# A change to a kernel

A Trainium2 kernel in raw Bass. Each change is traced through the code before it is run; then its result is given, and at the end why.

## The inputs

From the reference program:

~~~python
D_MODEL = 1024
BATCH = 1
SEQ = 256
DEPTH = 2
DEC_BATCH = 8
DEC_SEQ = 4
PAST_LEN = 2048
PAGE_SIZE = 128
N_BRANCH = 4
BRANCH_WIDTH = D_MODEL // N_BRANCH
EPS = 1e-6
GLA_HEADS = 4
GLA_HEAD_K = BRANCH_WIDTH // GLA_HEADS // 2
GLA_HEAD_V = BRANCH_WIDTH // GLA_HEADS
GLA_GATE_RANK = 16
GLA_GATE_TAU = 16.0
GLA_CHUNK = 32
MLA_HEADS = 4
MLA_NOPE_DIM = 64
MLA_ROPE_DIM = 32
MLA_V_DIM = BRANCH_WIDTH // MLA_HEADS
MLA_Q_LORA = 256
MLA_KV_LORA = 128
ROPE_THETA = 10000.0
Q_BLOCK = 128
RWKV_HEADS = 4
RWKV_HEAD = BRANCH_WIDTH // RWKV_HEADS
RWKV_DECAY_LORA = 64
RWKV_A_LORA = 64
RWKV_GATE_LORA = 128
RWKV_LN_EPS = 64e-5
MLSTM_HEADS = 4
MLSTM_HEAD_QK = BRANCH_WIDTH // MLSTM_HEADS
MLSTM_HEAD_V = BRANCH_WIDTH // MLSTM_HEADS
MLSTM_CHUNK = 64
MEM_LEN = 256
CA_HEADS = 4
CA_HEAD_DIM = D_MODEL // CA_HEADS
D_FF = 2816
CONV_W = 3
GLA_SIZES = (GLA_HEADS * GLA_HEAD_K, GLA_HEADS * GLA_HEAD_K, GLA_HEADS * GLA_HEAD_V, GLA_GATE_RANK, GLA_HEADS * GLA_HEAD_V)
~~~

The reference program's inputs, by name, type and shape:

~~~text
x_prompt: float32 [1, 256, 1024]
x_sample: float32 [8, 4, 1024]
mem_prompt: float32 [1, 256, 1024]
cache_ckv: float32 [2, 160, 128, 128]
cache_kpe: float32 [2, 160, 128, 32]
page_table: int32 [8, 16]
cache_mem_k: float32 [2, 8, 256, 4, 256]
cache_mem_v: float32 [2, 8, 256, 4, 256]
state_gla: float32 [2, 8, 4, 32, 64]
state_rwkv: float32 [2, 8, 4, 64, 64]
state_rwkv_shift: float32 [2, 8, 1024]
state_mlstm_c: float32 [2, 8, 4, 64, 64]
state_mlstm_n: float32 [2, 8, 4, 64]
state_mlstm_m: float32 [2, 8, 4]
state_conv: float32 [2, 8, 2, 2816]
norm_pre_mix: float32 [2, 1024]
norm_post_mix: float32 [2, 1024]
norm_pre_ca: float32 [2, 1024]
norm_post_ca: float32 [2, 1024]
norm_pre_ffn: float32 [2, 1024]
norm_post_ffn: float32 [2, 1024]
w_in: float32 [2, 1024, 7352]
gla_w_gate2: float32 [2, 16, 128]
gla_b_gate: float32 [2, 128]
gla_norm: float32 [2, 64]
mla_norm_q: float32 [2, 256]
mla_norm_kv: float32 [2, 128]
mla_w_uq: float32 [2, 256, 384]
mla_w_uk: float32 [2, 4, 128, 64]
mla_w_uv: float32 [2, 4, 128, 64]
rwkv_mu: float32 [2, 1024]
rwkv_w0: float32 [2, 256]
rwkv_w2: float32 [2, 64, 256]
rwkv_a0: float32 [2, 256]
rwkv_a2: float32 [2, 64, 256]
rwkv_g2: float32 [2, 128, 256]
rwkv_k_k: float32 [2, 256]
rwkv_k_a: float32 [2, 256]
rwkv_r_k: float32 [2, 4, 64]
rwkv_ln_w: float32 [2, 256]
rwkv_ln_b: float32 [2, 256]
mlstm_i_bias: float32 [2, 4]
mlstm_f_bias: float32 [2, 4]
mlstm_norm: float32 [2, 256]
w_branch: float32 [2, 4, 256, 1024]
w_out: float32 [2, 1024, 1024]
ca_norm_mem: float32 [2, 1024]
ca_w_q: float32 [2, 1024, 1024]
ca_w_k: float32 [2, 1024, 1024]
ca_w_v: float32 [2, 1024, 1024]
ca_w_o: float32 [2, 1024, 1024]
ffn_w_up: float32 [2, 1024, 5632]
ffn_conv_w: float32 [2, 3, 2816]
ffn_conv_b: float32 [2, 2816]
ffn_w_down: float32 [2, 2816, 1024]
~~~

## The kernel

This version passes the check below. Parts that the changes do not touch are left out, as marked.

~~~python
from contextlib import ExitStack
import numpy as np
import concourse.bass as bass
from concourse import mybir
F32 = mybir.dt.float32
I32 = mybir.dt.int32
ALU = mybir.AluOpType
ACT = mybir.ActivationFunctionType
AX = mybir.AxisListType
P = 128
D = 1024
KD = D // P
L = 2
TP, NB, TS = 256, 8, 4
# ... lines 15 to 30 left out
SCALE_MLA = 96.0 ** -0.5
# ... lines 32 to 76 left out
    tiles, at = [], 0
# ... lines 78 to 163 left out
for _n, _names in (
        (1, "halo first_scaled ca_ot"),
        (5, "gate_made"),
        (2, "ca_max ca_o ca_oc ca_p ca_pn ca_pt ca_ptc ca_s conv_halo mla_max mla_ol mla_olc mla_p mla_pn mla_pt mla_ptc mla_s"),
        (3, "rw_bg rw_bgc rw_pair rw_pairm"),
        (4, "ca_max_s ca_p_s ca_pn_s ca_pt_s ca_pts ml_b ml_e ml_s ml_w mla_max_s mla_maxt mla_nm mla_ols mla_os mla_ot mla_p_s mla_pt_s "
            "mla_pts mla_top mla_topt rw_st"),
# ... lines 171 to 185 left out
EACH.update({f"kv_full{b}": 16 * PAGES for b in range(NB)})
def program(nc, t_in, t_out):
    with ExitStack() as ctx:
        def sb(name, shape, dt=F32):
            return ctx.enter_context(nc.sbuf_tensor(name, shape, dt))
        sems = {}
        def S(name):
            name = SERIES.get(name, name)
            if name not in sems:
                sems[name] = ctx.enter_context(nc.semaphore(name))
            return sems[name]
        now = [0]
        def at(name, n=1):
            return S(name), n + PLACE.get(name, 0) + now[0] * EACH[SERIES.get(name, name)]
        def before(name, n=1):
            return S(name), n + PLACE.get(name, 0) + (now[0] - 1) * EACH[SERIES.get(name, name)]
        ring = sb("weight_ring", [P, RING, SLOT * P])
        con = sb("constants", [P, NCON])
        mat = sb("small_matrices", [P, NMAT])
        vec = sb("vectors", [P, L, NVEC])
        pages = sb("pages", [1, NB * PAGES], I32)
        X = sb("x_residual", [P, KD, N])
        H = sb("h_normed", [P, KD, N])
        O = sb("o_branches", [P, KD, N])
        SQ = sb("squares", [P, KD, N])
        PR = sb("projected", [P, RW, N])
        RE = sb("rwkv_projected", [P, 8, EXT])
        VT = sb("values_by_token", [P, 3, 512])
        RS = sb("rstd", [P, N])[:, :]
        r_hs = sb("rwkv_last_rows", [P, 8, NB])
        WORK = 18208
        L_WORK = 8640
        work = sb("work", [P, WORK])
        ps = ctx.enter_context(nc.psum_tensor("banks", [P, 8, 512], F32))
        def carve(word, *shape):
            n = int(np.prod(shape))
            assert word + n <= WORK, (word, n)
            a = work[:, word:word + n]
            if len(shape) == 2:
                a = a.rearrange("p (a b) -> p a b", a=shape[0])
            elif len(shape) == 3:
                a = a.rearrange("p (a b c) -> p a b c", a=shape[0], b=shape[1])
            return a, word + n
        def C(name, n=None, rows=P, r0=0):
            n = {"ident": P, "ones": P}.get(name, 1) if n is None else n
            return con[r0:r0 + rows, CON[name]:CON[name] + n]
        def V(name, j=0, rows=P):
            return vec[0:rows, now[0], VEC[name] + j:VEC[name] + j + 1]
        def M(name, a, b, r0=0, r1=P):
            return mat[r0:r1, MAT[name] + a:MAT[name] + b]
        ident = C("ident")
        eps, eps_r, one = C("eps"), C("eps_r"), C("one")
        slots = ring[:, :, :].rearrange("p a b -> p (a b)")
        sqf = SQ[:, :, :].rearrange("p a b -> p (a b)")
        of = O[:, :, :].rearrange("p a b -> p (a b)")
        def groups(tile, word, n):
            return [tile[:, w:w + GROUP].rearrange("p (i k) -> p i k", i=4) for w in range(word, word + n * GROUP, GROUP)]
        whole = groups(work, 0, 11)
        lent, o_half, first = groups(slots, 3 * SLOT * P, 3), groups(of, 4 * N, 1), groups(slots, 0, 4)
        kv = [whole[0:4], whole[4:8], lent + o_half, whole[8:11] + first[:1],
              whole[0:4], whole[4:8], whole[8:11] + o_half, first]
        def latents(b, j):
            return kv[b][j][:, :, 0:P]
        def turned(b, j):
            return kv[b][j][:, :, P:2 * P]
        def rotary(b, j):
# ... lines 252 to 257 stand in the diff
        g_t3, w0 = carve(w0, N)
        g_cum, w0 = carve(w0, N)
        g_eb, w0 = carve(w0, N)
        g_enb, w0 = carve(w0, N)
        g_ebe, w0 = carve(w0, N)
        g_q, w0 = carve(w0, N)
        g_k, w0 = carve(w0, N)
        g_ke, w0 = carve(w0, N)
        g_ktok, w0 = carve(w0, 3, P)
        g_att, w0 = carve(w0, 3, 512)
        g_vb = sqf[:, 0:4 * NB * 64].rearrange("p (h n) -> p h n", h=4)
        g_st, w0 = carve(w0, NCH + 1, 64)
        g_ra, w0 = carve(w0, 2, N)
        g_s0, w0 = carve(w0, NB, 64)
        g_s1, _ = carve(g0, NB, 64)
        m_cqn, w0 = carve(g0, 2, N)
        m_qn, w0 = carve(w0, 2, N)
        m_rr, w0 = carve(w0, 2, N)
        m_ta, w0 = carve(w0, N)
        m_tb, w0 = carve(w0, N)
        m_ck, w0 = carve(w0, N)
        m_cktok, w0 = carve(w0, 3, P)
        m_kp, w0 = carve(w0, N)
        m_qp, w0 = carve(w0, N)
        m_ql, w0 = carve(w0, 4, N)
        m_qz, w0 = carve(w0, NB // 2, 96)
        m_qpz, w0 = carve(w0, NB // 2, 288)
        m_sq, _ = carve(w0, 3, N)
        m_ol, w0 = carve(w0, 4, N)
        m_top, w0 = carve(w0, NB // 2)
        m_otop, m_end = carve(w0, NB // 2)
        m_p = [sqf[:, i * 1024:(i + 1) * 1024].rearrange("p (h s) -> p h s", h=4) for i in range(2)]
        m_pt, _ = carve(g0 + 768, 2, 4, P)
        m_mx, m_nm, m_sum, m_rec = ([sqf[:, 2048 + 8 * k + 4 * i:2052 + 8 * k + 4 * i] for i in range(2)] for k in range(4))
        m_ps = sqf[:, 0:512]
        m_pts = sqf[:, 512:1024].rearrange("p (i r) -> p i r", i=4)
        m_own = sqf[:, 1024:1024 + P]
        m_po = sqf[:, 1152:1152 + NS]
        m_selr = sqf[:, 1184:1216]
        m_sums = sqf[:, 1216:1218]
        m_recs = sqf[:, 1218:1219]
        m_tops = sqf[0:1, 1220:1220 + NS]
        m_row = sqf[0:1, 1252:1252 + P]
        m_pot = sqf[0:NS, 1380:1380 + P]
        m_os = sqf[:, 1508:1764]
        prf = PR[:, :, :].rearrange("p a b -> p (a b)")
        l_x, l_t = O[:, 2, :], O[:, 3, :]
        l_fe, l_ie, l_me = (prf[:, k * EXT:(k + 1) * EXT] for k in range(3))
        l_nm = l_fe[:, 0:N]
        l_b = prf[:, 3 * EXT:3 * EXT + N]
        L_WE, L_EM, L_WI, L_SO = 0, N, 2 * N, 2 * N + NS
        l_rows = prf[:, 3 * EXT + N:3 * EXT + N + 2 * N + NS + NB]
        assert 3 * EXT + 3 * N + NS + NB <= MIX1 * N
        l_g, w0 = carve(m_end, N)
        l_mo, w0 = carve(w0, 1 + NB)
        l_m0, w0 = carve(w0, NB)
        assert L_WORK + 8500 <= m_end
        w0 = L_WORK
        l_gw, w0 = carve(w0, 24)
        l_kw, w0 = carve(w0, 3, 256)
        l_w, w0 = carve(w0, 4, 416)
        l_vb, w0 = carve(w0, 2, NB * 64)
        l_c0, w0 = carve(w0, 2, NB * 64)
        l_n0, w0 = carve(w0, 2, NB)
        l_nq, w0 = carve(w0, 2, NS)
        l_so, w0 = carve(w0, 2, NB)
# ... lines 324 to 431 left out
        class Steps:
            def __init__(self, eng, chain):
                self.eng, self.chain, self.n = eng, chain, {}
            def __call__(self, ins, signal=None):
                name = SERIES.get(signal or self.chain, signal or self.chain)
                self.n[name] = self.n.get(name, 0) + 1
                own = self.n[name] - now[0] * EACH.get(name, 0)
                assert signal not in PLACE or 0 < own - PLACE[signal] <= TIMES[name], signal
# ... lines 440 to 454 left out
        with nc.Block() as block:
            @block.sync
            def _(sp):
                for k in range(KD):
                    sp.dma_start(X[:, k, :], t_in["x"][:, k, :]).then_inc(S(f"load_x{k}"), 16)
# ... lines 460 to 492 left out
                for k in range(KD):
                    sp.wait_ge(*at("post_ffn_done", k + 1))
                    sp.dma_start(t_out["y"][:, k, :], X[:, k, :]).then_inc(S("store_y"), 16)
# ... lines 496 to 583 left out
            def _(pe):
                for layer in range(L):
# ... lines 586 to 591 left out
                    def turn(out, in_):
                        k = in_.shape[0]
                        return nc.tensor.transpose(out, in_, ident[0:k, 0:k])
# ... lines 595 to 606 left out
                    def fill(blocks):
                        for i in range(filled[0], filled[0] + blocks):
                            (g, t), k = late[i // KD], i % KD
                            if k == 0:
                                bank_free(g)
                            slot_here(t[2] + k)
                            last = mm(ps[:, BANK[g], 0:N], block_of(t[2] + k), H[:, k, :], start=k == 0, stop=k == KD - 1)
                            if k == KD - 1:
                                last.then_inc(S("gemm_done"), 1)
                        filled[0] += blocks
# ... lines 617 to 641 left out
                    def mix(until):
                        for g, t, k in mixture[mixed[0]:until]:
                            d, n = t[1]
                            if k == 0:
                                bank_free(g)
                                if t[0] == "up" and d == 0 and n >= 2:
                                    pe.wait_ge(*at("ml_done" if n == 3 else "rw_done"))
                            slot_here(t[2] + k)
                            last = mm(ps[:, BANK[g], 0:N], block_of(t[2] + k), H[:, k, :] if t[0] == "gate" else O[:, 2 * n + k, :],
                                      start=k == 0, stop=k == t[3] - 1)
                            if k == t[3] - 1:
                                last.then_inc(S("gemm_done"), 1)
                        mixed[0] = until
# ... lines 655 to 708 left out
                    for i, (c0, n) in enumerate(TT):
                        last = turn(ps[0:n, 5, i * P:(i + 1) * P], g_ke[:, c0:c0 + n])
# ... lines 711 to 717 left out
                    fill(4)
# ... lines 719 to 732 left out
                    fill(8)
# ... lines 734 to 757 left out
                    fill(16)
                    pe.wait_ge(*at("mla_cq"))
                    for j in range(4):
                        for k in range(2):
                            last = mm(ps[:, 2 + j, 0:N], M("uq", k * 512 + j * P, k * 512 + (j + 1) * P), m_cqn[:, k, :],
                                      start=k == 0, stop=k == 1)
                    pe.wait_ge(*at("gla_done"))
                    pe.wait_ge(*at("mla_norm"))
                    for i, (c0, n) in enumerate(TT):
                        last = turn(ps[0:n, 0, i * P:(i + 1) * P], m_ck[:, c0:c0 + n])
                    last.then_inc(S("mla_q"), 1)
                    fill(8)
                    pe.wait_ge(*at("mla_qn"))
                    for h in range(4):
                        hb, hp = 64 * (h % 2), h // 2
                        last = put(ps[:, h, 0:N], M("uk", hp * P, (hp + 1) * P, hb, hb + 64), m_qn[hb:hb + 64, hp, :])
                    last.then_inc(S("mla_ql"), 1)
                    fill(4)
                    pe.wait_ge(*at("mla_qlc"))
                    for qt in range(2):
                        nk = (qt + 1) * P
                        q = slice(qt * P, (qt + 1) * P)
                        for odd in range(2):
                            if odd:
                                fence(last)
                            two = [(h, slice(32 * h, 32 * h + 32), ps[:, 2 * qt + h // 2, 256 * odd:256 * odd + nk])
                                   for h in (odd, 2 + odd)]
                            for h, r, out in two:
                                put(out, m_ql[:, h, q], m_ck[:, 0:nk])
                            for h, r, out in two:
                                last = add(out, m_qp[r, q], m_kp[r, 0:nk])
                        last.then_inc(S("mla_s"), 1)
                    fill(16)
                    for qt in range(2):
                        pe.wait_ge(*at("mla_pn", qt + 1))
                        for b in range(qt + 1):
                            for h in range(4):
                                last = turn(ps[:, 4 + b, h * P:(h + 1) * P], m_p[qt][:, h, b * P:(b + 1) * P])
                        last.then_inc(S("mla_pt"), 1)
                        fill(8)
                        pe.wait_ge(*at("mla_ptc", qt + 1))
                        for h in range(4):
                            for b in range(qt + 1):
                                last = mm(ps[:, qt, h * P:(h + 1) * P], m_cktok[:, b, :], m_pt[:, b, h, :],
                                          start=b == 0, stop=b == qt)
                        last.then_inc(S("mla_ol"), 1)
                        fill(4)
                    pe.wait_ge(*at("mla_qs"))
                    put(ps[:, 2, 0:P], ident, C("bias_own", P))
                    for b in range(NB):
                        g, f = b // 2, b % 2
                        add(ps[0:NS, 2, NS * g:NS * g + NS], m_qz[:, g, 32 * f:32 * f + 32], m_ck[:, TP:N])
                    for b in range(NB):
                        g, f = b // 2, b % 2
                        last = add(ps[0:NS, 2, NS * g:NS * g + NS], m_qpz[0:32, g, P * f:P * f + 32], m_kp[0:32, TP:N])
                    last.then_inc(S("mla_own"), 1)
                    def scores(b):
                        g, f = b // 2, b % 2
                        bank = S_BANK[g]
                        if b == 4:
                            pe.wait_ge(*at("mla_olc", 2))
                        pe.wait_ge(*at(f"kv_full{b}", 16 * PAGES))
                        out = [ps[32 * j:32 * j + 32, bank, :].rearrange("p (i k) -> p i k", i=4) for j in range(4)]
                        for j in range(4):
                            mm(out[j], m_qz[:, g, 32 * f:32 * f + 32], turned(b, j), start=f == 0, stop=True, skip_group_check=True)
                        for k in range(0, P, 32):
                            for j in range(4):
# ... lines 825 to 835 stand in the diff
                            turn(ps[:, 3, i * P:(i + 1) * P], m_ps[:, i * P:(i + 1) * P])
                        turn(ps[0:NS, 2, 2 * P:3 * P], m_po).then_inc(S("mla_pt_s"), 1)
                    def values(g):
                        pe.wait_ge(*at("mla_pts", g + 1))
                        put(ps[:, 2, 384:385], C("sum_own", P), m_sums[:, 0:1])
                        add(ps[:, 2, 384:385], C("sum_own", P), m_sums[:, 1:2])
                        for b in (2 * g, 2 * g + 1):
                            c = P + P * (b % 2)
                            for i in range(4):
                                for j in range(4):
                                    r = slice(32 * j, 32 * j + 32)
                                    mm(ps[r, 2, c:c + P], m_pts[:, i, r], latents(b, j)[:, i, :],
                                       start=i == 0 and b % 2 == 0, stop=True, skip_group_check=True)
                            last = add(ps[0:NS, 2, c:c + P], m_pot[:, 0:NS], m_cktok[0:NS, 2, :])
                            last.then_inc(S("mla_pv"), 1)
                    def outputs(g):
                        pe.wait_ge(*at("mla_os", g + 1))
                        for f in range(2):
                            last = put(ps[:, 2, 16 * f:16 * f + 16], m_os[:, P * f:P * f + P], m_selr[:, 16 * f:16 * f + 16])
                        last.then_inc(S("mla_ot"), 1)
                    scores(0)
                    scores(1)
                    fill(4)
                    maxima(0)
                    scores(2)
                    maxima_back(0)
# ... lines 862 to 903 stand in the diff
                    for h in range(4):
                        hb = 64 * (h % 2)
                        last = put(ps[hb:hb + 64, h // 2, 0:N], M("uv", h * 64, (h + 1) * 64), m_ol[:, h, :])
                    last.then_inc(S("mla_o"), 1)
                    pe.wait_ge(*at("ml_exp"))
                    read_done(pe, "late")
                    pe.wait_ge(*at("mla_done"))
                    for i, (c0, n) in enumerate(TT):
                        turn(ps[0:n, 0, i * 8:i * 8 + 4], l_g[0:4, c0:c0 + n])
                        turn(ps[0:n, 0, i * 8 + 4:i * 8 + 8], l_rows[0:4, L_WE + c0:L_WE + c0 + n])
                    for hp in range(2):
                        sel = C("sel_p", 2 * P, 4)[:, hp * P:(hp + 1) * P]
                        put(ps[:, 1 + hp, 0:N], sel, l_rows[0:4, L_EM:L_EM + N])
                        put(ps[:, 3, hp * NS:(hp + 1) * NS], sel, l_rows[0:4, L_WI:L_WI + NS])
                        put(ps[:, 3, 64 + hp * NB:64 + (hp + 1) * NB], sel, l_rows[0:4, L_SO:L_SO + NB])
                    for i, (c0, n) in enumerate(TT):
                        for hp in range(2):
                            c = i % 2 * 256 + hp * P
                            last = turn(ps[0:n, 4 + i // 2, c:c + P], PR[:, MK + hp, c0:c0 + n])
                    last.then_inc(S("ml_turned"), 1)
                    mix(20)
                    pe.wait_ge(*at("ml_k"))
                    for hp in range(2):
                        if hp:
                            pe.wait_ge(*at("ml_em"))
                        for h in (2 * hp, 2 * hp + 1):
                            bias = ps[:, (4, 5, 1, 2)[h], :]
                            sel = C("sel_h", 4 * P, 4)[:, h * P:(h + 1) * P]
                            put(bias[:, 0:128], ident, C("bias_m", 416)[:, 0:128])
                            add(bias[:, 256:416], ident, C("bias_m", 416)[:, 256:416])
                            add(bias[:, 0:256], sel, l_nm[0:4, 0:TP])
                            add(bias[:, 256:416], sel, l_nm[0:4, P:N]).then_inc(S("ml_b"), 1)
                        if hp:
                            mix(24)
                            pe.wait_ge(*at("ml_w", 2))
                        pair = [(ps[:, 3 * odd, :], PR[64 * odd:64 * odd + 64, MK + hp, :], PR[64 * odd:64 * odd + 64, MQ + hp, :])
                                for odd in range(2)]
                        for qk, k, q in pair:
                            put(qk[:, 0:256], k[:, 0:P], q[:, 0:TP])
                        for qk, k, q in pair:
                            put(qk[:, 256:384], k[:, P:TP], q[:, P:TP])
                        for qk, k, q in pair:
                            put(qk[0:NS, 384:416], k[:, TP:N], q[:, TP:N]).then_inc(S("ml_s"), 1)
                        mix(22 + 4 * hp)
                    pe.wait_ge(*at("ml_w", 4))
                    halves = [(h, slice(64 * (h % 2), 64 * (h % 2) + 64), h // 2) for h in range(4)]
                    def lhs(den, h, i, n):
                        return C("ones", 64, n) if den else VT[0:n, i, 256 + h * 64:256 + (h + 1) * 64]
                    sums = [(den, h, r, hp, ps[r, 3 * hp if den else 4 + hp, :]) for den in range(2) for h, r, hp in halves]
                    for den, h, r, hp, out in sums:
                        put(out[:, 0:P], lhs(den, h, 0, P), l_w[:, h, 0:P])
                    mix(26)
                    for den, h, r, hp, out in sums:
                        put(out[:, P:TP], lhs(den, h, 0, P), l_w[:, h, P:TP])
                    mix(28)
                    for den, h, r, hp, out in sums:
                        add(out[:, P:TP], lhs(den, h, 1, P), l_w[:, h, 256:384])
                    mix(30)
                    for den, h, r, hp, out in sums:
                        put(out[:, TP:N], lhs(den, h, 2, NS), l_w[0:NS, h, 384:416])
                    mix(32)
                    for b in range(NB):
                        if b % 2 == 0 and b:
                            mix(32 + b)
                        for den, h, r, hp, out in sums[:4]:
                            add(out[:, TP + b * TS:TP + (b + 1) * TS], l_c0[r, hp, b * 64:(b + 1) * 64],
# ... lines 970 to 1026 left out
                    def rw_pairs(i):
# ... lines 1028 to 1045 left out
                        for two, sources in enumerate(((r_al, r_kk), (r_cs, SQ[:, 4:6, :]))):
                            if i == 2 and two:
                                pe.wait_ge(*at("rw_tokc", 5))
                            for kind, src in enumerate(sources):
                                for hp in range(2):
                                    c = kind * 256 + hp * P
                                    last = turn(ps[0:n, RW_TOKENS[i][two], c:c + P], src[:, hp, t])
# ... lines 1053 to 1159 left out
                    for hp in range(2):
                        last = turn(ps[0:NS, 1, hp * P:(hp + 1) * P], r_x[2][:, hp, 0:NS])
# ... lines 1162 to 1212 left out
                    def mem_turns(g):
                        pe.wait_ge(*at("ca_pn_s", g + 1))
                        for b in (2 * g, 2 * g + 1):
                            for s in range(2):
                                c = b % 2 * 256 + s * P
                                last = turn(ps[:, 4 + g, c:c + P], c_ps[:, b, s * P:(s + 1) * P])
# ... lines 1219 to 1232 left out
                    for qt in range(2):
                        pe.wait_ge(*at("ca_pn", qt + 1))
                        for b in range(2):
                            for h in range(4):
                                last = turn(ps[:, 2 * qt + b, h * P:(h + 1) * P], c_p[qt][:, h, b * P:(b + 1) * P])
# ... lines 1238 to 1262 left out
                    for j in range(2):
                        last = turn(ps[:, 3, j * P:(j + 1) * P], c_po[:, j * P:(j + 1) * P])
# ... lines 1265 to 1274 left out
            def _(act):
# ... lines 1276 to 1279 left out
                for layer in range(L):
# ... lines 1281 to 1283 left out
                    def copy(out, in_, signal=None):
                        step(A(out, in_, ACT.Copy), signal)
# ... lines 1286 to 1321 left out
                    squares("pre_mix", X, H)
# ... lines 1323 to 1378 left out
                    for qt in range(2):
                        nk = (qt + 1) * P
                        wait("mla_max", qt + 1)
                        for h in range(4):
                            c = h % 2 * 256
                            step(A(m_p[qt][:, h, 0:nk], ps[:, 2 * qt + h // 2, c:c + nk], ACT.Exp, bias=m_nm[qt][:, h:h + 1],
                                   scale=SCALE_MLA, accum_out=m_sum[qt][:, h:h + 1]), "mla_p" if h == 3 else None)
                    for i in range(3):
                        late_out()
                    for qt in range(2):
# ... lines 1389 to 1393 left out
                        copy(m_ol[:, :, qt * P:(qt + 1) * P], ps[:, qt, :].rearrange("p (h t) -> p h t", h=4), "mla_olc")
                        late_out()
                    def exps(g):
                        wait("mla_nm", g + 1)
                        step(A(m_ps, ps[:, S_BANK[g], :], ACT.Exp, bias=m_top[:, g:g + 1], scale=SCALE_MLA, accum_out=m_sums[:, 0:1]))
                        step(A(m_po, m_own[:, NS * g:NS * g + NS], ACT.Exp, bias=m_top[:, g:g + 1], scale=SCALE_MLA,
# ... lines 1400 to 1552 left out
                    squares("pre_ca", X, H, after="post_mix_done")
# ... lines 1554 to 1586 left out
                    squares("pre_ffn", X, H, after="post_ca_done")
# ... lines 1588 to 1607 left out
            def _(dve):
                step = Steps(dve, "dve_step")
                for layer in range(L):
# ... lines 1611 to 1614 left out
                    def tt(out, a, b, op, signal=None):
                        step(v.tensor_tensor(out, a, b, op), signal)
                    def ts(out, a, s1, s2, op0, op1=None, signal=None):
                        if op1 is None:
                            step(v.tensor_scalar(out, a, s1, None, op0), signal)
                        else:
                            step(v.tensor_scalar(out, a, s1, s2, op0, op1), signal)
                    def stt(out, a, s, b, op0, op1, signal=None):
                        step(v.scalar_tensor_tensor(out, a, s, b, op0, op1), signal)
                    def copy(out, in_, signal=None):
                        step(v.tensor_copy(out, in_), signal)
                    def fill(out, value, signal=None):
                        step(v.memset(out, value), signal)
                    MUL, ADD, SUB, MAX, MIN = ALU.mult, ALU.add, ALU.subtract, ALU.max, ALU.min
# ... lines 1629 to 1640 left out
                    def residual(name):
# ... lines 1642 to 1645 left out
                        for k in range(KD):
                            tt(O[:, k, :], O[:, k, :], RS[:, :], MUL)
                            tt(X[:, k, :], X[:, k, :], O[:, k, :], ADD, name + "_done")
                    fill(RE[:, :, 0:1], 0.0)
# ... lines 1650 to 1660 left out
                    ts(g_t1, ps[:, 4, 0:N], V("gla_b"), None, ADD)
                    stt(g_t2, g_t1, -1.0, g_t1, MUL, MIN, "gla_abs")
                    wait("ml_f")
                    ts(l_x[0:4, :], ps[0:4, 5, 0:N], V("f_bias", 0, 4), None, ADD)
# ... lines 1665 to 1703 left out
                    tt(m_ta[0:32, :], PR[64:96, MIX1, :], C("cos", N, 32, 64), MUL)
                    tt(m_tb[0:32, :], PR[96:128, MIX1, :], C("sin", N, 32, 96), MUL)
                    tt(m_kp[0:32, :], m_ta[0:32, :], m_tb[0:32, :], ADD)
                    for r in (32, 64, 96):
                        copy(m_kp[r:r + 32, :], m_kp[0:32, :], "mla_norm" if r == 96 else None)
                    wait("mla_q")
                    copy(m_qn, ps[:, 2:4, 0:N])
                    tt(m_ta, ps[:, 4, 0:N], C("cos", N), MUL)
                    tt(m_tb, ps[:, 5, 0:N], C("sin", N), MUL)
                    tt(m_qp, m_ta, m_tb, ADD)
                    copy(m_cktok[:, 0:2, :], ps[:, 0, 0:2 * P].rearrange("p (a b) -> p a b", a=2))
                    copy(m_cktok[0:NS, 2, :], ps[0:NS, 0, 2 * P:3 * P], "mla_qn")
                    qpz = m_qpz.rearrange("p g (f z) -> p g f z", f=2)
                    qz = m_qz.rearrange("p g (f z) -> p g f z", f=2)
                    def pairs(ap):
                        return ap[:, TP:N].rearrange("p (g f t) -> p g f t", f=2, t=TS)
                    fill(m_qz, 0.0)
                    fill(m_qpz, 0.0)
                    for h in range(4):
                        copy(qpz[0:32, :, :, TS * h:TS * h + TS], pairs(m_qp[32 * h:32 * h + 32]))
                    for k in range(1, 4):
                        copy(qpz[32 * k:32 * k + 32, :, :, 32 * k:32 * k + 16], qpz[0:32, :, :, 0:16])
                    wait("mla_qlc")
                    for h in range(4):
                        copy(qz[:, :, :, TS * h:TS * h + TS], pairs(m_ql[:, h, :]), "mla_qs" if h == 3 else None)
                    for qt in range(2):
                        nk = (qt + 1) * P
                        wait("mla_s", qt + 1)
                        four = ps[:, 2 * qt:2 * qt + 2, :].rearrange("p a (b s) -> p a b s", b=2)[:, :, :, qt * P:nk]
                        tt(four, four, C("bias_tok", P).rearrange("p (a b s) -> p a b s", a=1, b=1).broadcast_to([P, 2, 2, P]), ADD)
                        step(v.tensor_reduce(m_mx[qt].rearrange("p (a b) -> p a b", a=2),
                                             ps[:, 2 * qt:2 * qt + 2, :].rearrange("p a (b s) -> p a b s", b=2)[:, :, :, 0:nk],
                                             AX.X, MAX))
                        ts(m_nm[qt], m_mx[qt], -SCALE_MLA, None, MUL, signal="mla_max")
                    for qt in range(2):
                        nk = (qt + 1) * P
                        wait("mla_p", qt + 1)
                        step(v.reciprocal(m_rec[qt], m_sum[qt]))
                        p = m_p[qt][:, :, 0:nk]
                        tt(p, p, m_rec[qt].rearrange("p (h o) -> p h o", o=1).broadcast_to([P, 4, nk]), MUL, "mla_pn")
                    fill(l_fe[0:4, :], NEG)
                    fill(l_ie[0:4, :], 0.0)
                    ts(ext_prompt(l_ie[0:4]), PR[0:4, MIX1, 0:TP], V("i_bias", 0, 4), None, ADD)
                    ts(ext_sample(l_ie[0:4]), smp(PR[0:4, MIX1, :]), V("i_bias", 0, 4), None, ADD)
                    wait("load_m0", 16)
                    copy(per_batch(l_ie[0:4, 1 + TP:EXT], 1 + TS)[:, :, 0:1], l_m0[0:4, :].rearrange("p (b o) -> p b o", o=1))
                    wait("ml_log")
                    stt(l_x[0:4, :], l_x[0:4, :], 0.0, l_t[0:4, :], MIN, SUB)
                    copy(ext_prompt(l_fe[0:4]), l_x[0:4, 0:TP])
                    copy(ext_sample(l_fe[0:4]), smp(l_x[0:4]))
                    step(v.tensor_tensor_scan(l_me[0:4, :], l_fe[0:4, :], l_ie[0:4, :], 0.0, ADD, MAX))
                    step(v.tensor_tensor_scan(l_b[0:4, :], C("reset_m", N, 4), l_x[0:4, :], 0.0, MUL, ADD))
                    tt(l_nm[0:4, 0:TP], l_b[0:4, 0:TP], ext_prompt(l_me[0:4]), SUB)
                    tt(smp(l_nm[0:4]), smp(l_b[0:4]), ext_sample(l_me[0:4]), SUB)
                    tt(l_g[0:4, 0:TP], ext_prompt(l_ie[0:4]), l_b[0:4, 0:TP], SUB)
                    tt(smp(l_g[0:4]), ext_sample(l_ie[0:4]), smp(l_b[0:4]), SUB)
                    rows = l_rows[0:4]
                    tt(rows[:, L_EM:L_EM + N], l_nm[0:4, :], l_b[0:4, :], SUB)
                    m0 = l_m0[0:4, :].rearrange("p (b o) -> p b o", o=1)
                    tt(per_batch(rows[:, L_WI:L_WI + NS], TS), smp(l_nm[0:4]), bc(m0, [4, NB, TS]), ADD)
                    ts(rows[:, L_WE:L_WE + TP], l_g[0:4, 0:TP], l_nm[0:4, TP - 1:TP], None, ADD)
                    nm_end = smp(l_nm[0:4])[:, :, TS - 1:TS]
                    tt(per_batch(rows[:, L_WE + TP:L_WE + N], TS), smp(l_g[0:4]), bc(nm_end, [4, NB, TS]), ADD)
                    copy(l_mo[0:4, 0:1], l_me[0:4, TP:TP + 1])
                    copy(l_mo[0:4, 1:1 + NB].rearrange("p (b o) -> p b o", o=1), ext_sample(l_me[0:4])[:, :, TS - 1:TS])
                    tt(rows[:, L_SO:L_SO + NB].rearrange("p (b o) -> p b o", o=1), m0, nm_end, ADD, "ml_rows")
# ... lines 1770 to 1798 stand in the diff
                    copy(l_gw[0:NS, 16:24], ps[0:NS, 0, 16:24], "ml_gw")
                    for i, (c0, n) in enumerate(TT):
                        c = i % 2 * 256
                        for h0, nh, r0 in ((0, 4, 0),) if i < 2 else ((0, 4, 0), (2, 2, 64)):
                            tt(l_kw[r0:r0 + n, i, h0 * 64:(h0 + nh) * 64].rearrange("p (h k) -> p h k", h=nh),
                               ps[0:n, 4 + i // 2, c + h0 * 64:c + (h0 + nh) * 64].rearrange("p (h k) -> p h k", h=nh),
                               l_gw[0:n, i * 8 + 4 + h0:i * 8 + 4 + h0 + nh].rearrange("p (h o) -> p h o", o=1)
                               .broadcast_to([n, nh, 64]), MUL)
                    stt(l_qw, ps[:, 3, 0:2 * NS].rearrange("p (a b) -> p a b", a=2), 0.125, PR[:, MQ:MQ + 2, TP:N], MUL, MUL)
                    copy(l_so, ps[:, 3, 64:64 + 2 * NB].rearrange("p (a b) -> p a b", a=2), "ml_k")
                    copy(l_h, ps[:, 1:3, 0:N], "ml_em")
                    wait("load_ml", 32)
                    def spread(out, r0, src, signal=None):
                        tt(out[r0:r0 + NS].rearrange("p h (b v) -> p h b v", b=NB),
                           src.rearrange("p (h o v) -> p h o v", h=2, o=1).broadcast_to([NS, 2, NB, 64]),
                           C("batch", NB, NS).rearrange("p (o b u) -> p o b u", o=1, u=1)
                           .broadcast_to([NS, 2, NB, 64]), MUL, signal)
                    for hp in range(2):
                        spread(l_vb, 64 * hp, VT[0:NS, 2, 256 + hp * P:256 + (hp + 1) * P])
                    tt(l_nq.rearrange("p a (b t) -> p a b t", b=NB), l_qw.rearrange("p a (b t) -> p a b t", b=NB),
                       l_n0.rearrange("p a (b o) -> p a b o", o=1).broadcast_to([P, 2, NB, TS]), MUL)
                    ups = enumerate(tiles_of("up"))
                    def up_out():
                        k, (g, t) = next(ups)
                        d, n = t[1]
                        wait("gemm_done", g + 1)
                        if k in MADE_LATER:
                            wait("gate_made", MADE_LATER.index(k) + 1)
                        else:
                            wait("bank_read_act", gate_read(d, n))
                        tt(RS if n else mixed_rows[:, d, :], ps[:, BANK[g], 0:N], gate_place(k), MUL, "bank_read_dve")
                        if n:
                            tt(mixed_rows[:, d, :], mixed_rows[:, d, :], RS, ADD, "mixed" if n == 2 else None)
                        if k == MEM_SCALED_AT:
                            normed("mem", c_mem, c_rs)
                    tt(r_d, RE[:, :, 0:EXT - 1], RE[:, :, 1:EXT], SUB)
                    copy(r_sh[:, :, 0:1], RE[:, :, TP:TP + 1])
                    copy(r_sh[:, :, 1:1 + NB], RE[:, :, 1 + TP:EXT].rearrange("p a (b t) -> p a b t", t=1 + TS)[:, :, :, TS])
                    for h in range(4):
                        wait("ml_e", h + 1)
                        if h % 2 == 0:
                            wait("ml_s", h + 2)
                        qk = ps[:, 3 * (h % 2), :]
                        stt(l_w[:, h, 0:384], qk[:, 0:384], 0.125, l_w[:, h, 0:384], MUL, MUL)
                        stt(l_w[0:NS, h, 384:416], qk[0:NS, 384:416], 0.125, l_w[0:NS, h, 384:416], MUL, MUL, "ml_w")
                        for j in (2 * h, 2 * h + 1):
                            stt(SQ[:, j, 0:TP], r_d[:, j, 0:TP], V("mu", j), ext_prompt(RE[:, j, :]), MUL, ADD)
                            stt(smp(SQ[:, j, :]), per_batch(r_d[:, j, TP:EXT - 1], 1 + TS)[:, :, 1:1 + TS], V("mu", j),
                                ext_sample(RE[:, j, :]), MUL, ADD, "rw_pm" if j == 7 else None)
                    for i in range(3):
                        up_out()
                    wait("ml_num")
                    copy(l_den[:, 0, :], ps[:, 0, 0:N])
                    copy(l_den[:, 1, :], ps[:, 3, 0:N], "ml_dc")
                    stt(l_den, l_den, -1.0, l_den, MUL, MAX)
                    tt(l_den, l_den, l_h, MAX)
                    step(v.reciprocal(l_den, l_den))
                    tt(l_h, ps[:, 4:6, 0:N], l_den, MUL, "ml_h")
                    wait("ml_mean")
                    stt(l_h, ps[:, 4:6, 0:N], -1.0 / 64, l_h, MUL, ADD, "ml_c")
                    wait("ml_ds")
                    for hp in range(2):
                        c0 = l_c0[:, hp, :].rearrange("p (b v) -> p b v", b=NB)
                        tt(c0, c0, l_so[:, hp, :].rearrange("p (b o) -> p b o", o=1).broadcast_to([P, NB, 64]), MUL)
                        tt(l_c0[:, hp, :], l_c0[:, hp, :], ps[:, 1 + hp, :], ADD)
                    tt(l_n0, l_n0, l_so, MUL)
# ... lines 1865 to 1868 left out
                    for hp in range(2):
                        ts(r_kk[:, hp, :], rk[:, hp, :], V("k_k", hp), None, MUL)
# ... lines 1871 to 1877 left out
                    ts(r_t, ps[:, 4:6, 0:N], 1e-24, 2.0 ** 20, MAX, MUL, "rw_clamped")
# ... lines 1879 to 1890 left out
                    for hp in range(2):
                        ts(r_t[:, hp, :], r_a[:, hp, :], 1.0, V("k_a", hp), SUB, MUL)
# ... lines 1893 to 1998 left out
                    def mem_maxima(g):
                        b2 = slice(2 * g, 2 * g + 2)
                        wait("ca_ss_s", 2 * g + 2)
                        step(v.tensor_reduce(c_mx_s[:, b2], ps[:, 4 + g, :].rearrange("p (b s) -> p b s", b=2), AX.X, MAX))
                        ts(c_nm_s[:, b2], c_mx_s[:, b2], -SCALE_CA, None, MUL, signal="ca_max_s")
# ... lines 2004 to 2018 left out
                    for qt in range(2):
                        wait("ca_s", qt + 1)
                        q = slice(4 * qt, 4 * qt + 4)
                        step(v.tensor_reduce(c_mx[:, q], ps[:, 2 * qt:2 * qt + 2, :].rearrange("p a (b s) -> p (a b) s", b=2), AX.X, MAX))
                        ts(c_nm[:, q], c_mx[:, q], -SCALE_CA, None, MUL, signal="ca_max")
# ... lines 2024 to 2036 left out
                    for i in range(2):
                        fill(f_a[:, i, 0:2], 0.0, "conv_halo")
# ... lines 2039 to 2042 left out
                    for k in range(KF + 1):
                        if k < KF:
# ... lines 2045 to 2057 left out
                            ts(c, a[:, 0:EXC - 2], w[0], V("conv_b", k), MUL, ADD)
# ... lines 2059 to 2115 left out
        at = CON["sel_p"] + h // 2 * P + h % 2 * 64
# ... lines 2117 to 2251 left out
~~~

## The check

Each version is built for the chip and then run in the instruction-level simulator with its race detector on. The run must end, and the outputs must be finite and agree with the reference within bounds. A version can fail by a data race, a semaphore race, a deadlock, NaN or inf, wrong values, a read of memory that it has not written, or a refusal by the build. The simulator fills memory that was never written with NaN and refuses most reads of bytes that still belong to an earlier tile.

## Change 1, to the kernel above

~~~diff
--- before.py
+++ after.py
@@ -252,6 +252,7 @@
             return kv[b][j][:, :, 2 * P:PAGE_W]
         slot_after = {N_IN: 3, N_IN + 1: 3, N_IN + 2: 7}
         S_BANK = (4, 5, 0, 1)
+        TOP_BANK = (2, 0, 2, 4)
         g0 = 10496
         g_t1, w0 = carve(g0, N)
         g_t2, w0 = carve(w0, N)
@@ -825,11 +826,13 @@
                                 last = add(out[j][:, :, k:k + 32], m_qpz[:, g, P * f + k:P * f + k + 32], rotary(b, j))
                         last.then_inc(S("page_scores"), 1)
                     def maxima(g):
+                        if g == 1:
+                            pe.wait_ge(*at("mla_olc", 2))
                         pe.wait_ge(*at("mla_top", g + 1))
-                        turn(ps[0:1, 2, 0:P], m_top[:, g:g + 1]).then_inc(S("mla_topt"), 1)
+                        turn(ps[0:1, TOP_BANK[g], 0:P], m_top[:, g:g + 1]).then_inc(S("mla_topt"), 1)
                     def maxima_back(g):
                         pe.wait_ge(*at("mla_max_s", g + 1))
-                        turn(ps[:, 2, P:P + 1], m_row).then_inc(S("mla_maxt"), 1)
+                        turn(ps[:, TOP_BANK[g], P:P + 1], m_row).then_inc(S("mla_maxt"), 1)
                     def shares(g):
                         pe.wait_ge(*at("mla_p_s", g + 1))
                         for i in range(4):
@@ -862,42 +865,39 @@
                     scores(3)
                     shares(0)
                     fill(4)
+                    maxima(1)
                     values(0)
+                    maxima_back(1)
                     fill(4)
                     outputs(0)
                     fill(2)
-                    maxima(1)
-                    fill(2)
-                    maxima_back(1)
-                    fill(3)
                     shares(1)
                     fill(4)
                     values(1)
                     fill(4)
                     outputs(1)
-                    fill(2)
+                    fill(6)
                     scores(4)
-                    fill(3)
+                    fill(4)
                     scores(5)
                     mix(3)
                     maxima(2)
                     mix(5)
                     maxima_back(2)
+                    mix(6)
                     scores(6)
                     shares(2)
-                    mix(7)
+                    scores(7)
+                    maxima(3)
                     values(2)
-                    scores(7)
+                    maxima_back(3)
+                    mix(8)
                     outputs(2)
-                    mix(8)
-                    maxima(3)
-                    mix(9)
-                    maxima_back(3)
+                    mix(10)
+                    shares(3)
                     mix(12)
-                    shares(3)
-                    mix(13)
                     values(3)
-                    mix(15)
+                    mix(14)
                     outputs(3)
                     mix(16)
                     pe.wait_ge(*at("mla_ols", NB // 2))
@@ -1770,29 +1770,47 @@
                     wait("mla_own")
                     copy(m_own, ps[:, 2, 0:P])
                     step(v.tensor_reduce(m_otop, ps[:, 2, 0:P].rearrange("p (g k) -> p g k", k=NS), AX.X, MAX), "mla_own_max")
-                    for g in range(NB // 2):
+                    def page_tops(g):
                         wait("page_scores", 2 * g + 2)
                         step(v.tensor_reduce(m_top[:, g:g + 1], ps[:, S_BANK[g], :], AX.X, MAX))
                         tt(m_top[:, g:g + 1], m_top[:, g:g + 1], m_otop[:, g:g + 1], MAX, "mla_top")
+                    def query_tops(g):
                         wait("mla_topt", g + 1)
-                        step(v.tensor_reduce(m_tops, ps[0:1, 2, 0:P].rearrange("p (k q) -> p q k", k=4), AX.X, MAX))
+                        step(v.tensor_reduce(m_tops, ps[0:1, TOP_BANK[g], 0:P].rearrange("p (k q) -> p q k", k=4), AX.X, MAX))
                         copy(m_row.rearrange("p (k q) -> p k q", k=4),
                              m_tops.rearrange("p (o q) -> p o q", o=1).broadcast_to([1, 4, 32]), "mla_max_s")
+                    def tops_back(g):
                         wait("mla_maxt", g + 1)
-                        ts(m_top[:, g:g + 1], ps[:, 2, P:P + 1], -SCALE_MLA, None, MUL, signal="mla_nm")
+                        ts(m_top[:, g:g + 1], ps[:, TOP_BANK[g], P:P + 1], -SCALE_MLA, None, MUL, signal="mla_nm")
+                    def shares_turned(g):
                         wait("mla_pt_s", g + 1)
                         if g:
                             wait("mla_pv", 2 * g)
                         copy(m_pot, ps[0:NS, 2, 2 * P:3 * P])
                         copy(m_pts, ps[:, 3, :].rearrange("p (i r) -> p i r", i=4), "mla_pts")
+                    def latent_sums(g):
                         wait("mla_pv", 2 * g + 2)
                         step(v.reciprocal(m_recs, ps[:, 2, 384:385]))
                         ts(m_selr, C("sel_own", 32), m_recs, None, MUL)
                         copy(m_os, ps[:, 2, P:3 * P], "mla_os")
+                    def query_outputs(g):
                         wait("mla_ot", g + 1)
                         j = TP + 2 * TS * g
                         copy(m_ol[:, :, j:j + 2 * TS].rearrange("p h (f t) -> p h f t", f=2),
                              ps[:, 2, 0:32].rearrange("p (f h t) -> p h f t", f=2, h=4), "mla_ols")
+                    for g in (0, 2):
+                        page_tops(g)
+                        query_tops(g)
+                        tops_back(g)
+                        shares_turned(g)
+                        page_tops(g + 1)
+                        query_tops(g + 1)
+                        latent_sums(g)
+                        query_outputs(g)
+                        tops_back(g + 1)
+                        shares_turned(g + 1)
+                        latent_sums(g + 1)
+                        query_outputs(g + 1)
                     wait("mla_done")
                     wait("ml_turned")
                     copy(l_gw[:, 0:16], ps[:, 0, 0:16])
~~~

### Trace

1. Hunks in order.
   - `TOP_BANK = (2, 0, 2, 4)` is new.
   - `maxima` writes `ps[0:1, TOP_BANK[g], 0:P]`, with a `mla_olc` 2 wait for g=1. `maxima_back` writes column 128 of that bank.
   - The PE order of `scores/maxima/shares/values/outputs` changes, as do the `fill` and `mix` amounts.
   - The DVE loop over g becomes helpers run in pairs (0,1) and (2,3).

2. Fill totals. Printed fills before this section are 4+8+16+8+4+16+8+4+8+4 = 80, then 4 after `scores(1)`.
   - Old remainder: 4+4+2+2+3+4+4+2+3 = 28. New remainder: 4+4+2+4+4+6+4 = 28.
   - Both reach 112 blocks, 14 groups of 8. `mix` ends at 16 in both, and its arguments rise monotonically: 3,5,6,8,10,12,14,16. No block is lost.

3. Does the first pair deadlock?
   - DVE runs tops 0, query 0, back 0, shares_turned 0, tops 1, query 1, sums 0, outputs 0, back 1, shares_turned 1, sums 1, outputs 1.
   - PE `maxima(0)` needs `mla_top` 1 and `maxima_back(0)` needs `mla_max_s` 1. `shares(0)` needs `mla_p_s` 1, from ACT after `mla_nm` 1.
   - `maxima(1)` needs `mla_top` 2. DVE gets there after `mla_pt_s` 1, already issued by `shares(0)`, and `page_scores` 4, issued by `scores(3)`.
   - `values(0)` needs `mla_pts` 1, which DVE signals before tops 1. `maxima_back(1)` needs `mla_max_s` 2, from query 1 after `mla_topt` 2.
   - `outputs(0)` needs `mla_os` 1, which needs `mla_pv` 2, issued. DVE then takes `mla_ot` 1 and `mla_maxt` 2, both issued, and gives `mla_nm` 2. `shares(1)` follows. The printed chain moves forward.

4. Second pair. `scores(7)` and `maxima(3)` precede `values(2)`.
   - `mla_top` 4 needs `page_scores` 8 (issued by `scores(7)`) and `mla_pt_s` 3 (issued by `shares(2)`). `shares_turned(2)` also waits `mla_pv` 4, issued by `values(1)`.
   - `mla_max_s` 4 follows `mla_topt` 4. `mla_os` 3 follows `mla_pv` 6. `mla_nm` 4 follows `mla_ot` 3 and `mla_maxt` 4. No printed cycle appears.

5. Bank 0 for g=1. Its former content is the prompt output of qt 0, copied out by ACT.
   - Could the transpose overwrite it early, or collide with the copy? `pe.wait_ge(*at("mla_olc", 2))` covers both copies.
   - `scores(4)` later writes bank 0. DVE's last read there is `tops_back(1)`, and `outputs(1)` waits `mla_os` 2, which DVE signals later. Ordered.

6. Bank 4 for g=3. Page scores of g=0 are read by DVE (`page_tops(0)`) and by ACT (`exps(0)`). `shares(0)` waited `mla_p_s` 1, so both reads are done. The next printed PE write of bank 4 is in the mLSTM transposes, after `mla_done` and after the `mla_ols` 4 wait, which follows `tops_back(3)`. Closed on the printed lines. The `BANK` table is unseen.

7. Bank 2, by bank and not by address, since the Trainium skill on PSUM says two engines on one bank and quadrant collide.
   - While PE runs `values(0)` there, DVE may be in `query_tops(1)`, reading bank 0; `page_tops(1)` reads bank 5. For the second pair DVE reads banks 1 and 4.
   - `latent_sums` reads bank 2 after `mla_pv` 2g+2; PE's `maxima_back(1)` and `(3)` write banks 0 and 4.
   - `query_outputs(0)` reads bank 2 while PE only fills. `shares(1)` waits `mla_p_s` 2, which follows `mla_nm` 2, later in DVE order than that read.
   - `maxima(2)` in bank 2 waits `mla_top` 3, after `query_outputs(1)`.

8. Shared SBUF.
   - `m_row`: `query_tops(1)` rewrites it after `mla_topt` 2. `maxima_back(0)` precedes that transpose on PE, and matmuls complete in program order.
   - `m_sums`, `m_ps`, `m_po`: `exps(1)` needs `mla_nm` 2, after `mla_ot` 1, hence after `shares(0)` and `values(0)`.
   - `m_top` column 1 is distinct from column 0, which `exps(0)` used.
   - `m_pts` and `m_pot`: `shares_turned(1)` comes after `mla_pv` 2. `m_selr` and `m_os`: `latent_sums(1)` comes after `mla_ot` 1.

9. Written bits. `values(g)` starts with `put(ps[:, 2, 384:385], ...)`, then `start=i == 0 and b % 2 == 0` per quadrant. The start clears the bank × quadrant, so b odd overwrites first at columns 256:384. No other bank 2 matmul falls between its parts. `scores(4)` starts each quadrant of bank 0 at f=0, and `maxima(1)` came before it. `scores(5)` accumulates with no bank 0 write in between. Sums stay right.

10. Operand legality. Both transposes keep their shapes and only the bank changes. `maxima_back(1)` has K=1 and bank 0; its neighbour `values(0)` writes bank 2, so row tiles do not meet in a bank.

11. Series counts. Each signal is still made four times. Four-fold signals interleaved in the old loop could not have formed contiguous `PLACE` runs with one another, so the new interleaving should not upset them. The `PLACE` table itself is unseen.

12. ACT order is unchanged and mostly left out. Could a `late_out` before `exps(1)` wait for a group PE has not finished?
   - Old PE had 99 blocks before `shares(1)`, 12 groups complete. New PE has 94, 11 complete.
   - If ACT takes the twelfth group before `exps(1)`, PE waits `mla_p_s` 2 while ACT waits `gemm_done`. The printed lines do not show that placement.
   - The group filling from block 88 reuses banks at the same place after `values(0)`, so it adds no earlier demand.

13. Sync loads. `scores(4)` comes after 108 blocks instead of 109, both 13 complete groups. `scores(7)` comes after `mix(6)` instead of `mix(7)`, neither finishing a gate group. Page buffers of b=7 reuse b=3's place, released by `values(1)`, not by `values(2)`. The SP waits are left out.

14. Weighing. The riskiest new access is the bank 0 transpose for g=1, closed by the `mla_olc` 2 wait before and by `mla_os` 2 ahead of `scores(4)`. The remaining exposure is a deadlock through the unseen ACT order at 94 blocks. The printed lines support no fault, so a pass is expected.

Verdict before the run: it passes the check (chance of passing: 80 in 100).

### Result

The version passed the check. It also gave the right result on a Trainium2 chip.

## Why change 1 passed

A near version failed with a data race:

~~~text
PsumBankConflict: PSUM bank conflict (core 0): DVE READ(banks) and the earlier PE WRITE(banks) both use PSUM bank 2, partitions 0-31, and nothing orders them: the earlier instruction is PE instruction #461 and engine DVE is only synchronized with PE instructions through #459.
Prior Instruction I-5081 :  PE Matmult out=[dt.float32@banks_set+1408:[[4096, 128], [1, 1]]] in=[dt.float32@squares_set+1217:[[2304, 128], [1, 1]], dt.float32@constants_set+2148:[[4244, 128], [1, 128]]] start_tensor_calc=False stop_tensor_calc=True tile_size=(128, 128) tile_position=(0, 0) 
[cut]
~~~

From that version to this one:

~~~diff
--- before.py
+++ after.py
@@ -253,4 +253,5 @@
         slot_after = {N_IN: 3, N_IN + 1: 3, N_IN + 2: 7}
         S_BANK = (4, 5, 0, 1)
+        TOP_BANK = (2, 0, 2, 4)
         g0 = 10496
         g_t1, w0 = carve(g0, N)
@@ -826,9 +827,11 @@
                         last.then_inc(S("page_scores"), 1)
                     def maxima(g):
+                        if g == 1:
+                            pe.wait_ge(*at("mla_olc", 2))
                         pe.wait_ge(*at("mla_top", g + 1))
-                        turn(ps[0:1, 2, 0:P], m_top[:, g:g + 1]).then_inc(S("mla_topt"), 1)
+                        turn(ps[0:1, TOP_BANK[g], 0:P], m_top[:, g:g + 1]).then_inc(S("mla_topt"), 1)
                     def maxima_back(g):
                         pe.wait_ge(*at("mla_max_s", g + 1))
-                        turn(ps[:, 2, 400:401], m_row).then_inc(S("mla_maxt"), 1)
+                        turn(ps[:, TOP_BANK[g], P:P + 1], m_row).then_inc(S("mla_maxt"), 1)
                     def shares(g):
                         pe.wait_ge(*at("mla_p_s", g + 1))
@@ -1774,10 +1777,10 @@
                     def query_tops(g):
                         wait("mla_topt", g + 1)
-                        step(v.tensor_reduce(m_tops, ps[0:1, 2, 0:P].rearrange("p (k q) -> p q k", k=4), AX.X, MAX))
+                        step(v.tensor_reduce(m_tops, ps[0:1, TOP_BANK[g], 0:P].rearrange("p (k q) -> p q k", k=4), AX.X, MAX))
                         copy(m_row.rearrange("p (k q) -> p k q", k=4),
                              m_tops.rearrange("p (o q) -> p o q", o=1).broadcast_to([1, 4, 32]), "mla_max_s")
                     def tops_back(g):
                         wait("mla_maxt", g + 1)
-                        ts(m_top[:, g:g + 1], ps[:, 2, 400:401], -SCALE_MLA, None, MUL, signal="mla_nm")
+                        ts(m_top[:, g:g + 1], ps[:, TOP_BANK[g], P:P + 1], -SCALE_MLA, None, MUL, signal="mla_nm")
                     def shares_turned(g):
                         wait("mla_pt_s", g + 1)
~~~

The change lets DVE run `query_tops(g + 1)` while PE is already in `values(g)`. This is where it could most easily have broken: `values` writes bank 2 across all partitions, and no semaphore separates those writes from that DVE read. `TOP_BANK = (2, 0, 2, 4)` keeps it right, because the odd pairs read the transposed maxima from banks 0 and 4.

The near version kept `ps[0:1, 2, 0:P]` in `query_tops`. Its message names a PE write at `banks_set+1408`. 1408 is 2 × 512 + 384, which is bank 2 column 384. The operand `squares_set+1217` is the second column of `m_sums`, so PE #461 is the second sum matmul in `values`. DVE was synchronized only through #459, likely the `maxima` transpose that raises `mla_topt`. The DVE side is `query_tops(1)`: it and `query_tops(3)` are the only DVE reads of bank 2 that wait for a signal raised before `values` and are not themselves waited for by it, and PE #461 falls in `values(0)` of the first layer. The columns differ (0:128 against 384), but the message and the Trainium skill on PSUM both decide by bank and 32-partition quadrant.

Bank 0 is safe for g=1: `mla_olc` 2 comes before the transpose, and `mla_os` 2 comes after DVE's last read and before `scores(4)`. Bank 4's scores were read before `mla_p_s` 1.

The trace in hindsight. The forecast was right. Step 7 decided it: it set `values(0)` in bank 2 against `query_tops(1)` in bank 0 and judged by bank. Steps 5 and 6 closed the two borrowed banks.

Step 13 is false in "Page buffers of b=7 reuse b=3's place": `kv[7]` is `first`, and `kv[3]` is `whole[8:11] + first[:1]`, so one group of four is shared. Step 11 is also too wide in "Each signal is still made four times": PE makes `page_scores` and `mla_pv` once per b, eight times a layer, in both versions. The counts did not change, so its conclusion stands.

The pass settles, for the simulator, the doubts of steps 11 to 13: series tables, ACT's group order at 94 blocks and the SP waits. Those steps rested on left-out lines. Step 6 left the `BANK` table open, and step 10's row-tile remark does not cover the `fill` that follows `maxima_back(1)`.

To carry over. When a reorder lets one engine read a small PSUM result while PE goes on to later matmuls, compare the bank and quadrant of that read with every PE write issued after the signalling instruction; disjoint columns do not separate them.
